# A change to a kernel

A Trainium2 kernel in raw Bass. Each change is traced through the code before it is run; then its result is given, and at the end why.

## The inputs

From the reference program:

~~~python
D_MODEL = 1024
BATCH = 1
SEQ = 1024
DEPTH = 1
MIX_WIDTH = D_MODEL
ATTN_HEAD_DIM = 64
ATTN_WIDTH = MIX_WIDTH // 2
ATTN_HEADS = ATTN_WIDTH // ATTN_HEAD_DIM
ATTN_KV_HEADS = ATTN_HEADS // 4
ATTN_KV_WIDTH = ATTN_KV_HEADS * ATTN_HEAD_DIM
WINDOW = 128
ATTN_BLOCK = 128
HGRN_KEY_DIM = 128
HGRN_WIDTH = MIX_WIDTH - ATTN_WIDTH
HGRN_HEADS = HGRN_WIDTH // HGRN_KEY_DIM
HGRN_VAL_DIM = HGRN_WIDTH // HGRN_HEADS
HGRN_KEY_WIDTH = HGRN_HEADS * HGRN_KEY_DIM
CHUNK = 64
IN_SPLITS = (ATTN_WIDTH, ATTN_KV_WIDTH, ATTN_KV_WIDTH, HGRN_KEY_WIDTH, HGRN_KEY_WIDTH, HGRN_WIDTH, HGRN_WIDTH)
IN_COLS = sum(IN_SPLITS)
IN_OFFSETS = tuple(int(s) for s in np.cumsum(IN_SPLITS)[:-1])
D_FF = ((8 * D_MODEL) // 3 + 255) // 256 * 256
CONV_WIDTH = 3
N_MOD = 6
EPS = 1e-6
POOL_WIDTH = D_MODEL // 2
POOL_WINDOWS = (2, 4, 8, 16)
N_POOL_GROUPS = len(POOL_WINDOWS)
POOL_GROUP_DIM = POOL_WIDTH // N_POOL_GROUPS
DIFF_HEAD_DIM = 64
N_DIFF_HEADS = D_MODEL // (4 * DIFF_HEAD_DIM)
def setup_inputs(seed=0):
    out = dict(first_inputs(seed))
    for name, value in second_inputs(seed + 1).items():
        if name != "x":
            out[name + "_2"] = value
    return out
def setup_inputs(seed=0):
    import zlib
    import numpy as np
    out = dict(_drawn_inputs(seed))
    spreads = {}
    factors = {'mix_norm_g': 3.098,
     'attn_sinks': 64.0,
     'attn_out_g': 9.968,
     'hgrn_lb_logits': 6.619,
     'hgrn_out_g': 5.482,
     'ffn_norm_g': 3.048,
     'conv_b': 8.0,
     'lam_q1_2': 5.934,
     'lam_k1_2': 5.034,
     'lam_q2_2': 64.0,
     'lam_k2_2': 64.0}
    for name, (base, spread) in spreads.items():
        noise = np.random.default_rng([zlib.crc32(name.encode()), seed]).standard_normal(out[name].shape)
        drawn = base * np.exp(spread * noise) if base else spread * noise
        out[name] = jnp.asarray(drawn.astype(out[name].dtype))
    for name, factor in factors.items():
        out[name] = (out[name] * factor).astype(out[name].dtype)
    return out
~~~

## The kernel

This version passes the check below. Parts that the changes do not touch are left out, as marked.

~~~python
import numpy as np
import concourse.bass as bass
from concourse import mybir
from concourse.alu_op_type import AluOpType as ALU
F32 = mybir.dt.float32
F32R = mybir.dt.float32r
U32 = mybir.dt.uint32
ACT = mybir.ActivationFunctionType
AX = mybir.AxisListType
P = 128
D = 1024
T = 1024
KD = D // P
NB = T // P
HALF = 512
QUART = T // 4
FF = 2816
FT = FF // P
FG = FT // 2
EPS = 1e-6
HEADS = 4
DH = 64
WINDOWS = (2, 4, 8, 16)
LEVELS = 7
# ... lines 25 to 28 left out
SLOPE_STEP = 2.0 ** (-8.0 / HEADS)
LAMBDA_INIT = 0.2
T_F, T_Q, T_I, T_G, T_QA, T_KA, T_VA = 0, 4, 8, 12, 16, 20, 21
# ... lines 32 to 35 left out
ADA_CHUNK = 512
ADA_FIRST = 4
# ... lines 38 to 40 left out
NORM_BANK = {0: 3, 1: 3, 2: 2, 3: 3, 4: 2, 5: 3, 6: 0}
# ... lines 42 to 50 left out
C_IDENT, C_AMASK, C_LMASK, C_DIST = 0, 128, 384, 384 + LEVELS * 64
# ... lines 52 to 55 left out
U_POOL = U_FFN1 + 6 * FG
# ... lines 57 to 65 left out
def build(nc, wstream, x_t, ada, cols_d, const_d, sinks_d, lams_d, pool_mix, x_spill, out, upto=99):
# ... lines 67 to 115 left out
    df_ssq = small("df_ssq", 8 * HEADS)
# ... lines 117 to 123 left out
    ada_first = at("ada_first", [P, ADA_FIRST, KD, ADA_CHUNK], F32, A0)
# ... lines 125 to 143 left out
    inv_rms = [xk(f"inv_rms{j}", [P, QUART], F32, 106 - j) for j in range(2)]
    ada_acc4 = wk("ada_acc4", [P, ADA_FIRST, ADA_CHUNK], F32, 4)
# ... lines 146 to 159 left out
    pool_p = xk("pool_p", [P, 4, T], F32, 80)
    pool_s = [xk(f"pool_s{s}", [P, T], F32, 96 + 4 * s) for s in range(2)]
    pool_w = xk("pool_w", [P, 4, P], F32, 104)
    qo = xk("qo", [P, 4, T], F32, 0)
# ... lines 164 to 170 left out
    vt = xk("vt", [P, 4, T], F32, 84)
# ... lines 172 to 176 left out
    ps = [nc.alloc_psum_tensor(f"ps{s}", [P, T], F32) for s in range(4)]
# ... lines 178 to 186 left out
    def sem(name):
        return nc.alloc_semaphore(name)
    class Chain:
        def __init__(self, eng, s):
            self.eng, self.s, self.base, self.n, self.i, self.per = eng, s, 0, 0, None, 0
        def value(self):
            return self.base + self.n if self.i is None else self.i * self.per + (self.base + self.n)
        def step(self, ins):
            ins.then_inc(self.s, 1)
            self.n += 1
        def wait(self, back=0):
            self.eng.wait_ge(self.s, self.value() - back if back else self.value())
        def enter(self, i, per):
            self.base, self.n, self.i, self.per = self.base + self.n, 0, i, per
        def leave(self, trips):
            assert self.n == self.per, (self.n, self.per)
            self.base, self.n, self.i = self.base + self.per * trips, 0, None
    raw_ready = [sem(f"raw_ready{s}") for s in range(2)]
    w_split = sem("w_split")
# ... lines 206 to 212 stand in the diff
                                                            sem("ada_rest_sum"), sem("mod_rest"))
    sq_ready, sq_added, stat_ready, rms_ready, rinv_ready, rb_ready = (
        sem("sq_ready"), sem("sq_added"), sem("stat_ready"), sem("rms_ready"), sem("rinv_ready"), sem("rb_ready"))
    sel_ready = sem("sel_ready")
# ... lines 217 to 219 left out
    f_ready, g_ready, hg_act = sem("f_ready"), sem("g_ready"), sem("hg_act")
    hg_k, hg_b, hg_d, hg_qe, hg_e, hg_qem, hg_kem, hg_p = (
        sem(n) for n in ("hg_k", "hg_b", "hg_d", "hg_qe", "hg_e", "hg_qem", "hg_kem", "hg_p"))
    hg_vs, hg_vt, hg_v, hg_kt, hg_ktok, hg_kv, hg_ss, hg_s, hg_cp, hg_dg, hg_dc, hg_o, hg_sq = (
# ... lines 224 to 230 stand in the diff
    mixed_hi, mixed_ready = sem("mixed_hi"), sem("mixed_ready")
    x_back = sem("x_back")
    out_free = sem("out_free")
    ffn = [{n: sem(f"ffn{b}_{n}") for n in ("conv0", "conv", "silu", "act", "hi", "act_ready", "dn_full",
                                            "dn_free")} for b in (1, 2)]
    fin_x, fin_ms, sg_ready, sg_added = sem("fin_x"), sem("fin_ms"), sem("sg_ready"), sem("sg_added")
    spilled = sem("spilled")
    pl_free, pl_w, pl_pooled, pl_mixed, pl_hi, pl_ready = (
        sem(n) for n in ("pl_free", "pl_w", "pl_pooled", "pl_mixed", "pl_hi", "pl_ready"))
# ... lines 240 to 242 left out
    vd_t, vd_ready, df_qs, df_s, df_m, df_ex, df_a, df_t, df_atr, df_pv, df_oc = (
        sem(n) for n in ("vd_t", "vd_ready", "df_qs", "df_s", "df_m", "df_ex", "df_a", "df_t", "df_atr",
                         "df_pv", "df_oc"))
    df_sq, df_root, df_on, df_ot = (sem(n) for n in ("df_sq", "df_root", "df_on", "df_ot"))
    do_hi_ready, do_ready = sem("do_hi_ready"), sem("do_ready")
    bb_full, bb_free, mx_hi, mx_ready = (sem(n) for n in ("bb_full", "bb_free", "mx_hi", "mx_ready"))
    o2_free, x_back2, post_scaled, post_even, post_odd, tile_sums = (
        sem(n) for n in ("o2_free", "x_back2", "post_scaled", "post_even", "post_odd", "tile_sums"))
# ... lines 251 to 258 stand in the diff
    def _(sp):
        def load_unit(u, s, first=False):
            if not first:
                sp.wait_ge(w_split, 2 * u - 2)
            sp.dma_start(raw[s][:, :], wstream[u, :, :]).then_inc(raw_ready[s], 16)
        def load_ada(j, first=False):
            if not first:
# ... lines 266 to 276 stand in the diff
        with sp.Fori(1, ADA_REST) as i:
            for s in range(2):
                load_unit(2 * i + s, s)
            load_ada(i)
        with sp.Fori(ADA_REST, UPTO.get(upto, UNITS) // 2) as i:
# ... lines 282 to 284 left out
    def _(pool):
# ... lines 286 to 290 left out
        pool.memset(eps[:, :], EPS).then_inc(eps_ready, 1)
        pool.wait_ge(ones_ready, 1)
        def split(u, s, i, first=False):
            pool.wait_ge(raw_ready[s], 16 * i + 16)
            if not first:
                pool.wait_ge(unit_done, u - 1)
# ... lines 297 to 303 left out
        with pool.Fori(1, IN_TILES // 2 + 1) as i:
            for s in range(2):
                split(2 * i + s, s, i)
        with pool.Fori(0, HEADS) as h:
# ... lines 308 to 312 left out
            for lv in range(LEVELS - 1):
                m = P >> (lv + 1)
                dst = d_s[(lv + 1) % 2].rearrange("p (b a m) -> p b a m", a=2, m=m)
# ... lines 316 to 319 left out
                pool.tensor_tensor(dst[:, :, 1, :], b4[:, :, 1, :], mid, ALU.subtract).then_inc(hg_d, 1)
# ... lines 321 to 334 left out
        for k in range(KD - 1):
# ... lines 336 to 338 left out
            else:
                pool.wait_ge(sg_added, k)
                pool.tensor_tensor(sg_sum[:, :], sg_sum[:, :], sg[k % 2][:, :], ALU.add).then_inc(sg_added, 1)
# ... lines 342 to 345 left out
        def post_odd_tiles(m, tmp):
            for k in range(1, KD, 2):
                pool.wait_ge(post_scaled, KD * m + k + 1)
                pool.tensor_tensor(x[:, k, :], x[:, k, :], tmp[k % 2][:, :], ALU.add).then_inc(post_odd, 1)
# ... lines 350 to 353 left out
    def _(pe):
        def unit_tile(ps_out, s, nk, off, hi, lo, first_k=0, start=True, stop=True):
            for k in range(nk):
                wsl = slice(off + k * P, off + (k + 1) * P)
                a, z = start and k == 0, stop and k == nk - 1
                for h in range(2):
                    sl = slice(h * HALF, (h + 1) * HALF)
                    pe.matmul(ps_out[:, sl], w_hi[s][:, wsl], hi[:, first_k + k, sl], start=a, stop=False)
                    pe.matmul(ps_out[:, sl], w_hi[s][:, wsl], lo[:, first_k + k, sl], start=False, stop=False)
                for h in range(2):
                    sl = slice(h * HALF, (h + 1) * HALF)
                    mm = pe.matmul(ps_out[:, sl], w_lo[s][:, wsl], hi[:, first_k + k, sl], start=False, stop=z)
            return mm
        def gemm_pair(i, u0, hi, lo, free):
            for s in range(2):
                pe.wait_ge(w_split, 2 * (2 * i + (u0 + s)) + 2)
                pe.wait_ge(free, 2 * i + (s + 1))
                unit_tile(ps[s], s, KD, 0, hi, lo).then_inc(unit_done, 1)
        def first_pair(u0, hi, lo, ready, count, dst=(ps[0], ps[1])):
            lead = 2
            pe.wait_ge(w_split, 2 * u0 + 2)
            for n in range(KD + lead):
                for s, k in ((0, n), (1, n - lead)):
                    if not 0 <= k < KD:
                        continue
                    if s == 0:
                        pe.wait_ge(ready, count + k + 1)
# ... lines 381 to 383 left out
                    if k == KD - 1:
                        mm.then_inc(unit_done, 1)
        def unit_half(dst, s, hf, hi, lo):
            sl = slice(hf * HALF, (hf + 1) * HALF)
            for k in range(KD):
                wsl = slice(k * P, (k + 1) * P)
                pe.matmul(dst, w_hi[s][:, wsl], hi[:, k, sl], start=(k == 0), stop=False)
                pe.matmul(dst, w_hi[s][:, wsl], lo[:, k, sl], start=False, stop=False)
                mm = pe.matmul(dst, w_lo[s][:, wsl], hi[:, k, sl], start=False, stop=(k == KD - 1))
            return mm
        def gemm(units, u0, hi, lo, free, first=0):
            with pe.Fori(first, units // 2) as i:
                gemm_pair(i, u0, hi, lo, free)
        def branch(u0, hi, lo, full, free):
            with pe.Fori(0, 2) as i:
                for s in range(2):
                    pe.wait_ge(w_split, 2 * (2 * i + (u0 + s)) + 2)
                    for n in range(2):
                        pe.wait_ge(free, 4 * i + (2 * s + n + 1))
                        unit_tile(ps[n], s, 4, n * 4 * P, hi, lo).then_inc(unit_done if n else full, 1)
        def sums(dst, src, start, stop):
            for j in range(4):
                mm = pe.matmul(dst[:, 0:QUART], sel[:, 96 - 32 * j:96 - 32 * j + P], src[:, j * QUART:(j + 1) * QUART],
                               start=start and j == 0, stop=stop and j == 3)
            return mm
        def spread(dst, src):
            for j in range(4):
                mm = pe.matmul(dst[:, j * QUART:(j + 1) * QUART], ident[:, 32 * j:32 * j + 1].broadcast_to([P, P]),
                               src[:, :], start=True, stop=True)
            mm.then_inc(rb_ready, 1)
        def norm(n):
            bank = ps[NORM_BANK[n]]
            pe.wait_ge(sq_added, (KD - 1) * (ADD_RUN[n] + 1))
            sums(bank, sq_sum, True, False)
            pe.wait_ge(sq_ready, KD * (SQ_RUN[n] + 1))
            sums(bank, sq[1], False, True).then_inc(stat_ready, 1)
            pe.wait_ge(rinv_ready, n + 1)
            spread(bank, inv_rms[0])
        def transposes(dst, src, n=NB):
            for j in range(n):
                mm = pe.transpose(dst[:, j * P:(j + 1) * P], src[:, j * P:(j + 1) * P], ident)
            return mm
        pe.wait_ge(ones_ready, 1)
        pe.wait_ge(const_ready, 16)
        pe.wait_ge(sel_ready, 2)
# ... lines 429 to 446 stand in the diff
                mm = pe.matmul(ps[3][:, HALF + n:HALF + n + 1], ada_rest[:, 0, n * P:(n + 1) * P], ones[:, :],
                               start=True, stop=True)
            mm.then_inc(ada_rest_sum, 1)
        first_pair(U_IN, h_hi, h_lo, h_ready, 0)
        ada_chunk(0)
        with pe.Fori(1, ATTN_UNITS // 2) as i:
# ... lines 453 to 456 left out
        transposes(ps[2], xw[:, T_VA, :]).then_inc(va_t, 1)
        def fill(n, f):
# ... lines 459 to 462 left out
            mm.then_inc(unit_done if f % 2 else fill_full, 1)
# ... lines 464 to 519 left out
        with pe.Fori(0, HEADS) as h:
# ... lines 521 to 524 left out
            for n, lv in enumerate(LEVEL_ORDER):
# ... lines 526 to 531 left out
                src = p_s[lv % 3] if lv < LEVELS - 1 else p_next
# ... lines 533 to 556 left out
            for c in range(NB):
                sl = slice(c * P, (c + 1) * P)
# ... lines 559 to 577 left out
        gemm(KD, U_OUT, h_hi, h_lo, out_free, first=1)
# ... lines 579 to 581 left out
        def ffn_phase(f, u0, hready):
            def up(t, k, unit):
                pe.wait_ge(w_split, 2 * unit + 2)
                unit_tile(ps[2 * t + k], k, KD, 0, h_hi, h_lo).then_inc(unit_done, 1)
# ... lines 586 to 616 left out
        pe.wait_ge(rinv_ready, 3)
        spread(ps[2], inv_rms[0])
        pe.wait_ge(rinv_ready, 4)
# ... lines 620 to 623 left out
        gemm(4, U_POOL, h_hi, h_lo, pl_free, first=1)
        gemm(4, U_Q, h_hi, h_lo, q_free)
        pe.wait_ge(pl_w, 16)
# ... lines 627 to 639 left out
        for t in range(4):
            pe.wait_ge(vd_ready, t - 1) if t >= 2 else None
            transposes(ps[t % 2], vt[:, t, :]).then_inc(vd_t, 1)
# ... lines 643 to 654 left out
        def gate_half(h, i):
# ... lines 656 to 660 left out
            mm.then_inc(unit_done if hf else gate_full, 1)
        with pe.Fori(0, HEADS) as h:
            diff_scores(h, 0)
            gate_half(h, 0)
            for i in range(NB):
# ... lines 666 to 672 left out
                if i:
                    pe.wait_ge(df_oc, NB * h + i)
# ... lines 675 to 680 left out
        for h in range(HEADS):
            pe.wait_ge(df_on, h + 1)
            transposes(ps[h], qo[:, h, :]).then_inc(df_ot, 1)
# ... lines 684 to 687 left out
        first_pair(U_OUT2, h_hi, h_lo, mx_ready, 0, dst=(ps[2], ps[3]))
        gemm(KD, U_OUT2, h_hi, h_lo, o2_free, first=1)
        norm(4)
        for k in range(KD):
            tile_sum(5, k)
        pe.wait_ge(rinv_ready, 6)
        spread(ps[NORM_BANK[5]], inv_rms[0])
        if upto < 9:
            return
        ffn_phase(ffn[1], U_FFN2, 3 * KD)
# ... lines 698 to 704 stand in the diff
        def squares(n, src, ready, gain=None):
            root_table()
            for k in range(KD):
                ready(k)
# ... lines 709 to 712 left out
                act.activation(sq[k % 2][:, :], src[:, k, :], ACT.Square).then_inc(sq_ready, 1)
                if gain is not None:
                    if k >= 2:
                        act.wait_ge(sg_added, k - 1)
                    act.activation(sg[k % 2][:, :], src[:, k, :], ACT.Square, scale=gain(k)).then_inc(sg_ready, 1)
        def root(dst, src, bias=eps):
            act.activation(dst[:, :], src[:, 0:QUART], ACT.Sqrt, bias=bias[:, :], scale=1.0 / D).then_inc(rms_ready, 1)
        def norm(n, src, ready):
            squares(n, src, ready)
            act.wait_ge(stat_ready, n + 1)
            root(inv_rms[0], ps[NORM_BANK[n]])
        def norm_split(m, shift=None):
            for k in range(KD):
                act.wait_ge(nrm_scaled, KD * m + k + 1)
                act.activation(h_hi[:, k, :], sq[k % 2][:, :], ACT.Identity,
                               bias=(mod[:, shift + k:shift + k + 1] if shift is not None else 0.0)).then_inc(nrm_hi, 1)
# ... lines 729 to 733 left out
        act.wait_ge(eps_ready, 1)
        norm(0, x, lambda k: act.wait_ge(x_ready[k // 4], 16))
# ... lines 736 to 741 left out
        for s, t in enumerate((T_VA, T_KA)):
            act.wait_ge(unit_done, U_IN + s + 1)
            act.activation(xw[:, t, :], ps[s][:, :], ACT.Identity, bias=col("b_in", t)).then_inc(in_free, 1)
        with act.Fori(1, ATTN_UNITS // 2) as i:
            for s in range(2):
                act.wait_ge(unit_done, 2 * i + (U_IN + s + 1))
                act.wait_ge(cols_ready, 16)
                act.activation(xw[:, 2 * i + (T_QA + s - 2), :], ps[s][:, :], ACT.Identity,
                               bias=colv("b_in")[:, 2 * i + (T_QA + s - 2), :]).then_inc(in_free, 1)
        act.wait_ge(va_t, 1)
        act.activation(va_tok[:, :, :], ps[2][:, :].rearrange("p (n f) -> p n f", n=NB), ACT.Copy).then_inc(at_pt, 1)
        act.sem_inc(fill_used, 1)
        def window(n, first=False):
            lo = P if first else 0
            def exps(j):
                act.wait_ge(at_m, 2 * n + (j + 1))
                for g in range(HEADS):
                    part = at_p[j][:, g * 256 + lo:(g + 1) * 256]
                    act.activation(part, part, ACT.Exp, bias=at_neg[:, 4 * j + g:4 * j + g + 1],
                                   accum_out=at_sum[:, 4 * j + g:4 * j + g + 1])
                act.activation(at_es[:, 4 * j:4 * j + 4], at_es[:, 4 * j:4 * j + 4], ACT.Exp).then_inc(at_e, 1)
            def turned(j):
                act.wait_ge(at_t, 2 * n + (j + 1))
                act.activation(at_pt_s[j][:, 4 * lo:], ps[2][:, 4 * lo:], ACT.Copy).then_inc(at_pt, 1)
            def filled(f):
                s, hf = f // 2, f % 2
                if hf:
                    act.wait_ge(unit_done, 2 * n + (U_IN + ATTN_UNITS + s + 1))
# ... lines 770 to 772 left out
                act.activation(xw[:, 2 * n + s, hf * HALF:(hf + 1) * HALF], half(ps[3], 1), ACT.Identity,
                               bias=colv("b_in")[:, 2 * n + s, :]).then_inc(fill_used, 1)
# ... lines 775 to 789 left out
        for h in range(HEADS):
            act.activation(xw[:, T_F + h, :], xw[:, T_F + h, :], ACT.Identity, scale=one_minus_lb[:, h:h + 1],
                           bias=lb[:, h:h + 1]).then_inc(hg_act, 1)
# ... lines 793 to 800 left out
        act.wait_ge(unit_done, U_IN + IN_TILES)
        act.sem_inc(hg_sq, 1)
        act.sem_inc(hg_e, 1)
        def finish(h):
# ... lines 805 to 807 left out
            for c in range(NB):
                sl = slice(c * P, (c + 1) * P)
                ins = act.activation(hb[:, 14, sl], ps[2][:, sl], ACT.Square, accum_out=hg_part[:, c:c + 1])
            ins.then_inc(hg_sq, 1)
            act.wait_ge(cols_ready, 16)
            act.wait_ge(hg_sq, h + 2)
            act.activation(hg_ssq[:, :].rearrange("p (h c) -> p h c", h=HEADS)[:, h, :], hg_part[:, :],
                           ACT.Copy).then_inc(hg_sum, 1)
        def head(h, first=False):
            act.activation(v_stage, xw[:, T_I + h, :], ACT.Copy).then_inc(hg_vs, 1)
            act.wait_ge(hg_d, 7 * h + 1)
            act.activation(k_e, d_s[0], ACT.Exp).then_inc(hg_e, 1)
            for lv in range(LEVELS - 1):
# ... lines 821 to 826 left out
                if lv == 2:
                    act.wait_ge(hg_vt, h + 1)
                    act.activation(v_tok, ps[0][:, :], ACT.Copy).then_inc(hg_v, 1)
                    act.wait_ge(hg_kt, h + 1)
                    act.activation(k_tok, ps[1][:, :], ACT.Copy).then_inc(hg_ktok, 1)
# ... lines 832 to 839 left out
        for n in range(NB):
            ins = act.activation(half(xw[:, T_KA, :], n % 2).rearrange("p (g f) -> p g f", g=HEADS),
                                 o_blocks[:, n, :, :], ACT.Square, accum_out=at_ssq[:, n:n + 1])
            ins.then_inc(at_sq, 1)
            if n >= 1:
                act.wait_ge(at_sq, n)
        act.wait_ge(fill_used, 4 * NB + 1)
# ... lines 847 to 852 stand in the diff
        act.dma_start(x, x_t).then_inc(x_back, 16)
        act.wait_ge(hg_sum, HEADS)
        act.wait_ge(at_sq, NB)
        act.activation(hg_rms[:, :], hg_ssq[:, :], ACT.Sqrt, bias=eps[:, :], scale=1.0 / P).then_inc(hg_root, 1)
        act.activation(at_rms[:, :], at_ssq[:, :], ACT.Sqrt, bias=eps[:, :], scale=1.0 / (4 * P)).then_inc(hg_root, 1)
        for h in range(HEADS):
            act.wait_ge(hg_done, h + 1)
            act.activation(h_hi[:, 2 * h, :], xw[:, T_G + h, :], ACT.Copy).then_inc(mixed_hi, 1)
            act.wait_ge(at_ot, h + 1)
            act.activation(h_hi[:, 2 * h + 1, :], ps[2 + h % 2][:, :], ACT.Copy, scale=col("attn_g", h)).then_inc(mixed_hi, 1)
        if upto < 4:
            return
        norm(1, x, lambda k: act.wait_ge(out_free, 2 + k + 1))
# ... lines 866 to 868 left out
        def ffn_phase(f, conv, u0):
            def tile(i, t, tail=False):
                act.wait_ge(unit_done, u0 + 2 * t + 1 if tail else 6 * i + (u0 + 4 * t - 1))
                if conv:
                    act.wait_ge(cols_ready, 16)
                    act.activation(conv_u[:, :], ps[2 * t][:, :], ACT.Identity, scale=colv("cw2")[:, 2 * i + t, :],
                                   bias=colv("cb")[:, 2 * i + t, :]).then_inc(f["conv0"], 1)
# ... lines 876 to 880 left out
                if not tail:
                    act.wait_ge(unit_done, 6 * i + (u0 + 2))
                act.activation(act_hi[:, t, :], act_f[:, :], ACT.Copy).then_inc(f["hi"], 1)
            for t in range(2):
                tile(0, t, tail=True)
            with act.Fori(1, FG) as i:
                for t in range(2):
                    tile(i, t)
        ffn_phase(ffn[0], True, U_FFN1)
        squares(2, x, lambda k: act.wait_ge(ffn[0]["dn_free"], 8 * (FG - 1) + k + 1), gain=lambda k: col("final_g", k))
        act.wait_ge(fin_ms, 1)
        root(inv_rms[0], ps[1], eps_sq)
        root(inv_rms[1], ps[0])
# ... lines 894 to 908 stand in the diff
            for s in range(2):
                act.wait_ge(unit_done, 2 * i + (U_Q + s + 1))
                act.wait_ge(spilled, 16)
                act.activation(qo[:, 2 * i + s, :], ps[s][:, :], ACT.Copy, scale=DH ** -0.5).then_inc(q_free, 1)
        for g in range(4):
            act.wait_ge(pl_mixed, g + 1)
            act.activation(br_hi[:, g, :], ps[2 + g % 2][:, :], ACT.Copy, scale=col("pool_scale", g)).then_inc(pl_hi, 1)
        act.wait_ge(q_free, 2 + 4)
        act.sem_inc(ba_free, 2)
        with act.Fori(0, KD // 2) as i:
            for s in range(2):
                if s:
                    act.wait_ge(unit_done, i + (U_BR_A + 1))
                else:
                    act.wait_ge(ba_full, i + 1)
                act.wait_ge(spilled, 16)
                act.activation(gated[:, 2 * i + s, :], ps[s][:, :], ACT.Copy, scale=0.5).then_inc(ba_free, 1)
        if upto < 7:
            return
        act.wait_ge(unit_done, U_BR_A + 4)
        act.wait_ge(ba_free, KD + 2)
        act.sem_inc(kv_free, 2)
        for base_t, dst in ((0, df_kv[:, :, 0, :]), (4, vt)):
            with act.Fori(0, 2) as i:
                for s in range(2):
                    act.wait_ge(unit_done, 2 * i + (U_KV + base_t + s + 1))
                    act.wait_ge(pl_pooled, 4)
                    act.activation(dst[:, 2 * i + s, :], ps[s][:, :], ACT.Copy).then_inc(kv_free, 1)
        for t in range(4):
            act.wait_ge(vd_t, t + 1)
# ... lines 939 to 949 stand in the diff
                                         accum_out=df_sum[:, c:c + 1])
                ins.then_inc(df_ex, 1)
                if i + 1 < NB:
                    act.activation(df_q[:, (i + 1) % 2, :], qo[:, h, (i + 1) * P:(i + 2) * P], ACT.Copy).then_inc(df_qs, 1)
                if i % 2:
                    act.wait_ge(unit_done, 4 * h + (U_GATE + i // 2 + 1))
                else:
                    act.wait_ge(gate_full, 4 * h + (i // 2 + 1))
                act.wait_ge(gate_used, NB * h + (i + 1))
                act.activation(gate_t[i % 2][:, :], half(ps[3], 1), ACT.Tanh, scale=0.5).then_inc(gate_tanh, 1)
# ... lines 960 to 972 stand in the diff
        act.wait_ge(lam_exp, 2)
        for h in range(HEADS):
            act.wait_ge(df_ot, h + 1)
            act.activation(do_hi[:, h, :], ps[h][:, :], ACT.Copy, scale=subln8[:, :]).then_inc(do_hi_ready, 1)
        for n in range(KD):
            act.wait_ge(bb_free, 2 + n + 1)
            act.activation(h_hi[:, n, :], gated[:, n, :], ACT.Copy).then_inc(mx_hi, 1)
        act.wait_ge(mx_ready, KD)
        act.dma_start(x, x_spill).then_inc(x_back2, 16)
        act.sem_inc(o2_free, 2)
        def out2_tile(k):
            act.wait_ge(unit_done, U_OUT2 + k + 1)
            act.activation(y2[:, k, :], ps[k % 2 if k >= 2 else 2 + k][:, :], ACT.Copy).then_inc(o2_free, 1)
            act.wait_ge(o2_free, 2 + k + 1)
        norm(4, y2, out2_tile)
        norm(5, x, lambda k: act.wait_ge(post_odd if k % 2 else post_even, k // 2 + 1))
# ... lines 989 to 992 left out
        norm(6, y_acc, lambda k: act.wait_ge(ffn[1]["dn_free"], 8 * (FG - 1) + k + 1))
        for k in range(KD):
            act.wait_ge(post_odd if k % 2 else post_even, KD // 2 + k // 2 + 1)
            act.dma_start(out[:, k, :], x[:, k, :]).then_inc(stored, 16)
        act.wait_ge(stored, 16 * KD)
    @block.vector
    def _(dve):
        chain = Chain(dve, dve_chain)
        def add_square(n, k):
# ... lines 1002 to 1005 left out
            else:
                dve.wait_ge(sq_added, (KD - 1) * ADD_RUN[n] + k)
                dve.tensor_tensor(sq_sum[:, :], sq_sum[:, :], sq[k % 2][:, :], ALU.add).then_inc(sq_added, 1)
        def norm(n, j=0):
            dve.wait_ge(rms_ready, n + 1)
            dve.reciprocal(inv_rms[j][:, :], inv_rms[j][:, :]).then_inc(rinv_ready, 1)
        def norm_split(m, n, src, gain, shift=None):
            def low(k):
                dve.wait_ge(nrm_hi, KD * m + k + 1)
                if shift is None:
                    ins = dve.tensor_tensor(h_lo[:, k, :], sq[k % 2][:, :], h_hi[:, k, :].bitcast(F32), ALU.subtract)
                else:
                    ins = dve.scalar_tensor_tensor(h_lo[:, k, :], sq[k % 2][:, :], mod[:, shift + k:shift + k + 1],
                                                   h_hi[:, k, :].bitcast(F32), ALU.add, ALU.subtract)
                ins.then_inc(h_ready, 1)
            dve.wait_ge(rb_ready, n + 1)
            for k in range(KD):
                if k >= 2:
                    low(k - 2)
                    dve.wait_ge(h_ready, KD * m + k - 1)
                dve.scalar_tensor_tensor(sq[k % 2][:, :], src[:, k, :], gain(k), ps[NORM_BANK[n]][:, :],
# ... lines 1027 to 1035 stand in the diff
                        ins = dve.tensor_scalar(dst[:, sl], src[:, k, sl], cond[:, 0:1], None, ALU.mult)
                    else:
                        chain.wait(1)
                        ins = dve.scalar_tensor_tensor(dst[:, sl], src[:, k, sl], cond[:, k:k + 1], dst[:, sl],
                                                       ALU.mult, ALU.add)
                    if inc is not None and k == KD - 1 and hh == 1:
                        ins.then_inc(inc, 1)
                    else:
                        chain.step(ins)
# ... lines 1045 to 1058 stand in the diff
        chain.step(dve.tensor_tensor(one_minus_lb[:, :], col("lb0", 0, 4), col("lb1", 0, 4), ALU.subtract))
        chain.step(dve.tensor_tensor_reduce(lams[:, 0:64], lams[:, 0:64], lams[:, 64:128], 1.0, 0.0, ALU.mult,
                                            ALU.add, lam_s[:, 0:1]))
        dve.tensor_tensor_reduce(lams[:, 128:192], lams[:, 128:192], lams[:, 192:256], 1.0, 0.0, ALU.mult,
                                 ALU.add, lam_s[:, 1:2]).then_inc(lam_ready, 1)
        dve.wait_ge(lam_exp, 2)
        chain.step(dve.tensor_scalar(one_minus_lb[:, :], lb[:, :], -1.0, 1.0, ALU.mult, ALU.add))
        chain.step(dve.tensor_tensor(neg_lam[:, :], lam_s[:, 3:4], lam_s[:, 2:3], ALU.subtract))
        chain.step(dve.tensor_scalar(subln8[:, :], col("subln"), 1.0 - LAMBDA_INIT, None, ALU.mult))
        chain.wait()
        chain.step(dve.tensor_scalar(neg_lam[:, :], neg_lam[:, :], -LAMBDA_INIT, None, ALU.add))
# ... lines 1070 to 1072 left out
        def ada_products(j):
            dve.wait_ge(ada_rest_ready, 16 * j + 16)
            ada_sum(ada_rest[:, 0, :], ada_rest, ada_rest_acc)
        def ada_mod(j):
            dve.wait_ge(ada_rest_sum, j + 1)
            dve.tensor_tensor(mod_v[:, j, :], ps[3][:, HALF:HALF + 4], ada_b_v[:, j, :], ALU.add).then_inc(mod_rest, 1)
        ada_products(0)
        ada_mod(0)
        with dve.Fori(1, ATTN_UNITS // 2) as i:
# ... lines 1082 to 1149 left out
        dve.wait_ge(unit_done, U_IN + IN_TILES)
# ... lines 1151 to 1157 left out
        def copy_scores(h, n):
# ... lines 1159 to 1167 left out
            dst = s_t.rearrange("p (c b a m) -> p c b a m", c=NB, a=2, m=m)[:, :, :, 1, :]
            msk = lmask[:, lv, :].rearrange("p (a b m) -> p a b m", a=1, m=m).broadcast_to([P, NB, P // (2 * m), m])
            dat = score_bank(n).rearrange("p (c b m) -> p c b m", c=NB, m=m)
            dve.copy_predicated(dst, msk, dat).then_inc(hg_cp, 1)
# ... lines 1172 to 1178 left out
        def state_step(h, c):
# ... lines 1180 to 1184 left out
            ins = dve.scalar_tensor_tensor(state[:, (c + 1) * P:(c + 2) * P], state[:, c * P:(c + 1) * P],
                                           chunk_decay[:, c:c + 1], ps[2][:, c * P:(c + 1) * P], ALU.mult, ALU.add)
            if c == NB - 2:
                ins.then_inc(hg_ss, 1)
# ... lines 1189 to 1192 left out
        def decays(h, ahead=0):
            dve.tensor_tensor_scan(b_c, resets, xw[:, (T_LN + ahead) + h, :], 0.0, ALU.mult, ALU.add).then_inc(hg_b, 1)
# ... lines 1195 to 1274 left out
        for n in range(KD):
            dve.wait_ge(unit_done, U_OUT + n + 1)
            dve.scalar_tensor_tensor(x[:, n, :], ps[n % 2][:, :], gate_m[:, n:n + 1], x[:, n, :],
                                     ALU.mult, ALU.add).then_inc(out_free, 1)
# ... lines 1279 to 1284 left out
        def ffn_phase(f, conv, u0, last_norm, residual):
            def product(i, t, first=False):
                u, v = ps[2 * t], ps[2 * t + 1]
                if conv:
# ... lines 1289 to 1292 left out
                    dve.scalar_tensor_tensor(conv_u[:, 2:], u[:, 0:T - 2], colv("cw0")[:, 2 * i + t, :],
                                             conv_u[:, 2:], ALU.mult, ALU.add).then_inc(f["conv"], 1)
                dve.wait_ge(f["silu"], 2 * i + (t + 1))
                dve.wait_ge(unit_done, u0 + 2 * t + 2 if first else 6 * i + (u0 + 4 * t))
# ... lines 1297 to 1303 left out
            def down(i, unit, last=False):
                for n in range(KD):
                    if n % 4 == 3:
                        dve.wait_ge(unit_done, unit + (n // 4 + 1))
# ... lines 1308 to 1332 left out
        dve.tensor_tensor(ps[1][:, 0:QUART], ps[1][:, 0:QUART], inv_rms[0][:, :], ALU.add).then_inc(fin_ms, 1)
# ... lines 1334 to 1337 left out
        for k in range(KD):
            dve.scalar_tensor_tensor(x[:, k, :], x[:, k, :], col("final_g", k), ps[3][:, :], ALU.mult,
                                     ALU.mult).then_inc(fin_x, 1)
        if upto < 6:
            return
        dve.wait_ge(pl_free, 2 + 4)
        for g, w in enumerate(WINDOWS):
            p = pool_p[:, g, :]
            src = p
            if g:
                dve.wait_ge(pl_pooled, g)
            for r in range(g + 1):
                sh = 1 << r
                dst = pool_s[r % 2]
# ... lines 1352 to 1354 left out
                src = dst
# ... lines 1356 to 1360 left out
            dve.scalar_tensor_tensor(pool_d[:, g, 16:], src[:, 16:], 1.0 / w, p[:, 16:], ALU.mult,
# ... lines 1362 to 1369 left out
        bias = const[:, C_DIST:C_DIST + T]
        dve.sem_inc(gate_used, 2)
        def diff_out(h, i):
            dve.wait_ge(df_pv, NB * h + (i + 1))
            dve.tensor_scalar(qo[:, h, i * P:(i + 1) * P], ps[3][:, 0:P], df_rec[:, 0:1], None,
                              ALU.mult).then_inc(df_oc, 1)
        def diff_head(h, gate):
            for i in range(NB):
# ... lines 1378 to 1382 left out
                chain.step(dve.memset(df_ratio[:, :], 0.0))
                for c in range(2):
                    chain.step(dve.tensor_tensor_reduce(df_e[c][:, 0:nk], ps[c][:, 0:nk], bias[:, T - nk:T], 1.0,
                                                        -3e38, ALU.add, ALU.max, df_max[:, c:c + 1]))
# ... lines 1387 to 1391 left out
                if i:
                    dve.wait_ge(df_oc, NB * h + i)
                chain.step(dve.reciprocal(df_rec[:, :], df_sum[:, :]))
                chain.wait()
                chain.step(dve.scalar_tensor_tensor(df_ratio[:, :], df_rec[:, 1:2], df_sum[:, 0:1], neg_lam[:, :],
                                                    ALU.mult, ALU.mult))
                chain.wait()
                dve.scalar_tensor_tensor(df_e[0][:, 0:nk], df_e[1][:, 0:nk], df_ratio[:, :], df_e[0][:, 0:nk],
# ... lines 1400 to 1408 stand in the diff
        def gate_b_tile(n, hf, t):
            return dve.tensor_scalar(gate_b[:, n - KD, hf * HALF:(hf + 1) * HALF], t[:, :], 1.0, None, ALU.add)
        for first, gate in ((0, gate_a), (HEADS // 2, gate_b_tile)):
            with dve.Fori(first, first + HEADS // 2) as h:
# ... lines 1413 to 1424 stand in the diff
        for h in range(HEADS):
            o_h = qo[:, h, :].rearrange("p (n f) -> p n f", n=NB)
            dve.tensor_tensor(o_h, o_h, df_rinv[:, NB * h:NB * h + NB].rearrange("p (n a) -> p n a", a=1)
                              .broadcast_to([P, NB, P]), ALU.mult).then_inc(df_on, 1)
# ... lines 1429 to 1439 left out
        for n in range(KD):
            if n % 2:
                dve.wait_ge(unit_done, U_BR_B + n // 2 + 1)
            else:
                dve.wait_ge(bb_full, n // 2 + 1)
            chain.step(dve.scalar_tensor_tensor(mix_t[n % 2][:, :], ps[n % 2][:, :], 0.5, gate_b[:, n, :], ALU.mult,
                                                ALU.mult))
            chain.wait()
            dve.tensor_tensor(gated[:, n, :], gated[:, n, :], mix_t[n % 2][:, :], ALU.add).then_inc(bb_free, 1)
# ... lines 1449 to 1451 left out
        def post(m, n, y, gain, tmp):
            def add(k):
                dve.wait_ge(post_scaled, KD * m + k + 1)
                dve.tensor_tensor(x[:, k, :], x[:, k, :], tmp[k % 2][:, :], ALU.add).then_inc(post_even, 1)
            dve.wait_ge(rb_ready, n + 1)
            for k in range(KD):
                if k >= 2:
                    dve.wait_ge(post_odd if k % 2 else post_even, KD // 2 * m + k // 2)
                dve.scalar_tensor_tensor(tmp[k % 2][:, :], y[:, k, :], col(gain, k), ps[NORM_BANK[n]][:, :],
                                         ALU.mult, ALU.mult).then_inc(post_scaled, 1)
                if k % 2:
                    add(k - 1)
# ... lines 1464 to 1510 left out
def kernel(**inputs):
# ... lines 1512 to 1549 left out
    args = {k: nc.dram_tensor(k, a.shape, mybir.dt.from_np(a.dtype), kind="ExternalInput").ap()
            for k, a in arrays.items()}
    args["x_spill"] = nc.dram_tensor("x_spill", (P, KD, T), F32, kind="Internal").ap()
    args["out"] = nc.dram_tensor("out", (P, KD, T), F32, kind="ExternalOutput").ap()
# ... lines 1554 to 1557 left out
~~~

## The check

Each version is built for the chip and then run in the instruction-level simulator with its race detector on. The run must end, and the outputs must be finite and agree with the reference within bounds. A version can fail by a data race, a semaphore race, a deadlock, NaN or inf, wrong values, a read of memory that it has not written, or a refusal by the build. The simulator fills memory that was never written with NaN and refuses most reads of bytes that still belong to an earlier tile. The race detector takes semaphore waits and drains, with what follows from them, as order. Queue order serves between TensorE's matmuls and transposes, except in the row-tile case below; on another engine it does not order a compute instruction's write after an earlier compute instruction's read, whatever the distance. It also counts as data races, when nothing orders them, two engines on one PSUM bank and 32-partition quadrant, reads included; two matmuls from different row tiles of one tiling mode into one bank and quadrant; and two Pool instructions in which different Q7 cores both read or both write the same 16 partitions, the cores being counted from each operand's start partition. A wait on an engine's compute instruction covers its earlier compute instructions. Most reads of SBUF or PSUM bytes last written under another tensor's name are refused, padding included.

## Change 1, to the kernel above

~~~diff
--- before.py
+++ after.py
@@ -206,7 +206,7 @@
     unit_done = sem("unit_done")
     cols_ready, const_ready = sem("cols_ready"), sem("const_ready")
     x_ready = [sem(f"x_ready{j}") for j in range(2)]
-    ada_first_ready = [sem(f"ada_first_ready{j}") for j in range(ADA_FIRST)]
+    ada_first_ready = [[sem(f"ada_first_ready{j}_{q}") for q in range(2)] for j in range(ADA_FIRST)]
     cond_ready, ones_ready, eps_ready = sem("cond_ready"), sem("ones_ready"), sem("eps_ready")
     ada_first_acc, ada_first_sum, mod_first = sem("ada_first_acc"), sem("ada_first_sum"), sem("mod_first")
     ada_rest_ready, ada_rest_acc, ada_rest_sum, mod_rest = (sem("ada_rest_ready"), sem("ada_rest_acc"),
@@ -224,7 +224,7 @@
         sem(n) for n in ("hg_vs", "hg_vt", "hg_v", "hg_kt", "hg_ktok", "hg_kv", "hg_ss", "hg_s", "hg_cp", "hg_dg",
                          "hg_dc", "hg_o", "hg_sq"))
     hg_sum, hg_root, hg_inv, hg_on, hg_ot, hg_done = (sem(n) for n in ("hg_sum", "hg_root", "hg_inv", "hg_on", "hg_ot", "hg_done"))
-    va_t, va_ready = sem("va_t"), sem("va_ready")
+    va_t = sem("va_t")
     at_q, at_s, at_m, at_e, at_t, at_pt, at_o, at_done = (
         sem(n) for n in ("at_q", "at_s", "at_m", "at_e", "at_t", "at_pt", "at_o", "at_done"))
     at_sq, at_on, at_ot = sem("at_sq"), sem("at_on"), sem("at_ot")
@@ -251,8 +251,8 @@
     lam_ready, lam_exp = sem("lam_ready"), sem("lam_exp")
     lam_loaded, sinks_loaded = sem("lam_loaded"), sem("sinks_loaded")
     y_zero = sem("y_zero")
-    fin_out, stored = sem("fin_out"), sem("stored")
-    dve_chain, act_chain, pool_chain = sem("dve_chain"), sem("act_chain"), sem("pool_chain")
+    stored = sem("stored")
+    dve_chain = sem("dve_chain")
     block_cm = nc.Block()
     block = block_cm.__enter__()
     @block.sync
@@ -266,11 +266,12 @@
                 sp.wait_ge(ada_rest_sum, j)
             sp.dma_start(ada_rest[:, :, :], ada[ADA_FIRST + j, :, :, :]).then_inc(ada_rest_ready, 16)
         sp.dma_start(cols[:, :], cols_d).then_inc(cols_ready, 16)
+        for j in range(2):
+            sp.dma_start(x[:, 4 * j:4 * j + 4, :], x_t[:, 4 * j:4 * j + 4, :]).then_inc(x_ready[j], 16)
         for j in range(ADA_FIRST):
-            sp.dma_start(ada_first[:, j, :, :], ada[j, :, :, :]).then_inc(ada_first_ready[j], 16)
-            if j >= ADA_FIRST - 2:
-                h = j - (ADA_FIRST - 2)
-                sp.dma_start(x[:, 4 * h:4 * h + 4, :], x_t[:, 4 * h:4 * h + 4, :]).then_inc(x_ready[h], 16)
+            for q in range(2):
+                sp.dma_start(ada_first[:, j, 4 * q:4 * q + 4, :], ada[j, :, 4 * q:4 * q + 4, :]).then_inc(
+                    ada_first_ready[j][q], 16)
         for s in range(2):
             load_unit(s, s, first=True)
         load_ada(0, first=True)
@@ -429,18 +430,16 @@
         def tile_sum(n, k):
             pe.wait_ge(sq_ready, KD * SQ_RUN[n] + k + 1)
             sums(ps[NORM_BANK[n]], sq[k % 2], k == 0, k == KD - 1).then_inc(tile_sums if k < KD - 1 else stat_ready, 1)
-        for k in range(KD // 2):
+        for k in range(KD):
             tile_sum(0, k)
+        pe.wait_ge(rinv_ready, 1)
+        spread(ps[NORM_BANK[0]], inv_rms[0])
         for j in range(16):
             if j % 4 == 0:
                 pe.wait_ge(ada_first_acc, j // 4 + 1)
             mm = pe.matmul(ps[2][:, j:j + 1], ada_acc4[:, j // 4, (j % 4) * P:(j % 4 + 1) * P], ones[:, :],
                            start=True, stop=True)
         mm.then_inc(ada_first_sum, 1)
-        for k in range(KD // 2, KD):
-            tile_sum(0, k)
-        pe.wait_ge(rinv_ready, 1)
-        spread(ps[NORM_BANK[0]], inv_rms[0])
         def ada_chunk(j):
             pe.wait_ge(ada_rest_acc, j + 1)
             for n in range(4):
@@ -698,7 +697,6 @@
         norm(6)
     @block.scalar
     def _(act):
-        chain = Chain(act, act_chain)
         def root_table():
             act.wait_ge(eps_ready, 1)
             act.activation(warm[:, :], eps[:, :], ACT.Sqrt)
@@ -847,6 +845,7 @@
         act.activation(xw[:, T_G:T_G + 4, :], xw[:, T_G:T_G + 4, :], ACT.Silu).then_inc(hg_act, 1)
         with act.Fori(1, HEADS) as h:
             head(h)
+        root_table()
         finish(HEADS - 1)
         if upto < 3:
             return
@@ -894,15 +893,14 @@
         norm_split(2)
         if upto < 6:
             return
-        act.wait_ge(fin_x, KD)
-        act.dma_start(x_spill, x).then_inc(spilled, 16)
-        act.dma_start(pool_w[:, :, :], pool_mix).then_inc(pl_w, 16)
         act.sem_inc(pl_free, 2)
-        with act.Fori(0, 2) as i:
-            for s in range(2):
-                act.wait_ge(unit_done, 2 * i + (U_POOL + s + 1))
-                act.wait_ge(eps_ready, 1)
-                act.activation(pool_p[:, 2 * i + s, :], ps[s][:, :], ACT.Copy).then_inc(pl_free, 1)
+        for t in range(4):
+            act.wait_ge(unit_done, U_POOL + t + 1)
+            act.activation(pool_p[:, t, :], ps[t % 2][:, :], ACT.Copy).then_inc(pl_free, 1)
+            if t == 1:
+                act.wait_ge(fin_x, KD)
+                act.dma_start(x_spill, x).then_inc(spilled, 16)
+                act.dma_start(pool_w[:, :, :], pool_mix).then_inc(pl_w, 16)
         act.wait_ge(pl_free, 2 + 4)
         act.sem_inc(q_free, 2)
         with act.Fori(0, 2) as i:
@@ -939,11 +937,16 @@
             act.activation(df_kv[:, t, 1, :], ps[t % 2][:, :], ACT.Copy).then_inc(vd_ready, 1)
         act.wait_ge(vd_t, 4)
         act.sem_inc(gate_tanh, 1)
+        def diff_square(h, i):
+            return act.activation(inv_rms[0][:, 0:P], qo[:, h, i * P:(i + 1) * P], ACT.Square,
+                                  accum_out=df_ssq[:, :].rearrange("p (h c) -> p h c", h=HEADS)[:, h, i:i + 1])
         with act.Fori(0, HEADS) as h:
             act.activation(df_k[:, :], df_kv[:, h, 0, :], ACT.Copy)
             act.activation(df_q[:, 0, :], qo[:, h, 0:P], ACT.Copy).then_inc(df_qs, 1)
             for i in range(NB):
                 nk = (i + 1) * P
+                if i:
+                    act.wait_ge(df_sq, (NB - 1) * h + (i - 1))
                 act.wait_ge(df_m, NB * h + (i + 1))
                 for c in range(2):
                     ins = act.activation(df_e[c][:, 0:nk], df_e[c][:, 0:nk], ACT.Exp, bias=df_neg[:, c:c + 1],
@@ -960,13 +963,16 @@
                 act.wait_ge(df_t, NB * h + (i + 1))
                 act.activation(df_at[:, 0:i + 1, :], ps[2][:, 0:nk].rearrange("p (n f) -> p n f", f=P),
                                ACT.Copy).then_inc(df_atr, 1)
+                if i:
+                    act.wait_ge(eps_ready, 1)
+                    act.wait_ge(df_oc, NB * h + i)
+                    diff_square(h, i - 1).then_inc(df_sq, 1)
+        root_table()
         act.wait_ge(df_oc, NB * HEADS)
-        for h in range(2, HEADS):
-            for i in range(NB):
-                sl = slice(i * P, (i + 1) * P)
-                ins = act.activation(vt[:, h, sl], qo[:, h, sl], ACT.Square, accum_out=df_ssq[:, NB * h + i:NB * h + i + 1])
-        ins.then_inc(df_sq, 1)
-        act.wait_ge(df_sq, 2)
+        for h in range(HEADS):
+            act.wait_ge(df_sq, (NB - 1) * HEADS + h)
+            diff_square(h, NB - 1).then_inc(df_sq, 1)
+        act.wait_ge(df_sq, NB * HEADS)
         act.activation(df_rms[:, :], df_ssq[:, :], ACT.Sqrt, bias=eps[:, :], scale=1.0 / P).then_inc(df_root, 1)
         if upto < 8:
             return
@@ -1027,9 +1033,11 @@
                                          ALU.mult, ALU.mult).then_inc(nrm_scaled, 1)
             low(KD - 2)
             low(KD - 1)
-        def ada_sum(dst, src, inc=None):
+        def ada_sum(dst, src, inc=None, ready=None):
             w = ADA_CHUNK // 2
             for k in range(KD):
+                if ready is not None and k % 4 == 0:
+                    dve.wait_ge(ready[k // 4], 16)
                 for hh in range(2):
                     sl = slice(hh * w, (hh + 1) * w)
                     if k == 0:
@@ -1045,14 +1053,14 @@
         dve.wait_ge(cols_ready, 16)
         dve.wait_ge(cond_ready, 1)
         for j in range(ADA_FIRST):
-            dve.wait_ge(ada_first_ready[j], 16)
-            ada_sum(ada_acc4[:, j, :], ada_first[:, j, :, :], ada_first_acc)
+            ada_sum(ada_acc4[:, j, :], ada_first[:, j, :, :], ada_first_acc, ready=ada_first_ready[j])
+            if j == 1:
+                norm(0)
         dve.wait_ge(ada_first_sum, 1)
         chain.step(dve.tensor_tensor(mod[:, 0:16], ps[2][:, 0:16], col("ada_b", 0, 16), ALU.add))
         chain.wait()
         dve.scalar_tensor_tensor(gain_m[:, :], mod[:, M_SCALE:M_SCALE + 8], 1.0, col("mix_g", 0, 8), ALU.add,
                                  ALU.mult).then_inc(mod_first, 1)
-        norm(0)
         dve.wait_ge(mod_first, 1)
         norm_split(0, 0, x, lambda k: gain_m[:, k:k + 1], M_SHIFT)
         dve.wait_ge(lam_loaded, 16)
@@ -1400,9 +1408,9 @@
                                          ALU.mult, ALU.add).then_inc(df_a, 1)
                 dve.wait_ge(gate_tanh, NB * h + (i + 2))
                 gate(4 * h + i // 2, i % 2, gate_t[i % 2]).then_inc(gate_used, 1)
-            chain.step(dve.tensor_scalar(bias, bias, SLOPE_STEP, None, ALU.mult))
             diff_out(h, NB - 1)
             dve.wait_ge(df_oc, NB * h + NB)
+            chain.step(dve.tensor_scalar(bias, bias, SLOPE_STEP, None, ALU.mult))
         def gate_a(n, hf, t):
             sl = slice(hf * HALF, (hf + 1) * HALF)
             return dve.scalar_tensor_tensor(gated[:, n, sl], t[:, :], 1.0, gated[:, n, sl], ALU.add, ALU.mult)
@@ -1413,12 +1421,6 @@
                 chain.enter(h - first, 5 * NB + 1)
                 diff_head(h, gate)
                 chain.leave(HEADS // 2)
-        for h in range(2):
-            for i in range(NB):
-                sl = slice(i * P, (i + 1) * P)
-                ins = dve.tensor_tensor_reduce(vt[:, h, sl], qo[:, h, sl], qo[:, h, sl], 1.0, 0.0, ALU.mult, ALU.add,
-                                               df_ssq[:, NB * h + i:NB * h + i + 1])
-        ins.then_inc(df_sq, 1)
         dve.wait_ge(df_root, 1)
         chain.step(dve.reciprocal(df_rinv[:, :], df_rms[:, :]))
         chain.wait()
~~~

### Trace

1. Hunks in order.
   - `ada_first_ready` becomes 4 x 2 semaphores.
   - `va_ready`, `fin_out`, `act_chain` and `pool_chain` are dropped.
   - SP loads `x` first, then `ada_first` in halves of four k.
   - PE runs all eight `tile_sum(0, k)` and the `spread` into `ps[3]` before the 16 matmuls into `ps[2]`.
   - ACT loses `chain` and gains `root_table()` before `finish(HEADS - 1)`.
   - The pool copies are unrolled, with the `x` spill and `pool_w` load after t = 1.
   - `diff_square` joins the head loop, with scratch `inv_rms[0]`, output `df_ssq` and semaphore `df_sq`; a tail follows the loop.
   - `ada_sum` gains `ready`, and DVE `norm(0)` moves after j = 1.
   - The `bias` scaling moves behind the `df_oc` wait.
   - The DVE square block goes.

2. Semaphore names. Four are removed and four added, so the total is unchanged against the 256 of the Trainium skill's overview. No printed ACT or Pool line uses `chain`, `va_ready` or `fin_out`. Omitted lines cannot be checked.

3. `ada_first` halves. For j = 0, q = 0 fills k 0..3 and q = 1 fills k 4..7. DVE waits `ready[0]` at k = 0 and `ready[1]` at k = 4, each for 16. Each semaphore carries one DMA, so no partial completions of two DMAs mix. For j = 3 the same holds. `chain.wait(1)` at k = 1, hh = 0 covers (0,0). At hh = 1 it covers (0,1), because one more step has been counted. At k = 7 the hh = 0 result is stepped and hh = 1 increments `ada_first_acc`. PE waits on that later instruction, which covers the earlier one.

4. Does the new PE order cycle? `tile_sum(0, k)` needs `sq_ready` k + 1, which needs `x_ready` and buffer release through earlier tile sums. DVE finishes `ada_sum` for j = 0 and 1, then runs `norm(0)` to give `rinv_ready` 1, and PE spreads. None of these needs the later `ada_first_acc` 4. PE then takes j = 0..15, waiting for 1, 2, 3, 4. DVE waits `ada_first_sum` only after j = 3. There is no cycle.

5. PSUM there. `spread` overwrites `ps[3]` columns 0:256 after ACT read them, ordered by `rms_ready`, then `rinv_ready`. DVE reads `ps[3]` only after `rb_ready` 1. The 16 sums go to `ps[2]`, a separate tensor. `ada_chunk(0)` reuses `ps[3]` after `first_pair`, whose last wait is for eight `h_ready`, so DVE's reads are over.

6. Memory there. `inv_rms[0]` is now written while `ada_first` chunks 2 and 3 are alive; earlier, all four were consumed first. Do the two overlap? `ada_first` is 4 * 8 * 512 * 4 = 65,536 bytes at `A0`, and `inv_rms[0]` is at xk 106. The definitions of `A0` and `xk` are left out, so no overlap is shown. The `h_hi` writes still follow all of `ada_sum`.

7. `root_table()` writes only `warm` and reads `eps`. The last `warm` write was in the first norm, and many self-waits such as `act.wait_ge(hg_sq, h + 2)` stand between. The next is in `norm(1)`, after `act.wait_ge(at_sq, NB)` and the `out_free` waits, whose producers depend on later ACT instructions. The Trainium skill puts copy in every table set as filler. Loads are placed where needed, so values are unaffected.

8. Pool copies. `pl_free` is 2 at the start. t = 0 waits `U_POOL + 1` and makes 3; t = 1 makes 4; t = 2 and 3 make 5 and 6. PE's pair i = 1 waits for 3 and 4. The final waits for 6 agree. Does `fin_x` wait on anything from ACT after this point? Formerly ACT waited for it before any `pl_free` increment, so it depended on none. Units `U_POOL` and `U_POOL + 1` need no `pl_free` of 3, so t = 0 and 1 proceed.

9. `pool_p` (xk 80..96) is now written before `fin_x`. Could it overlap `x`? In the former order the `pool_p` writes also lacked a wait on `spilled`, while the DMA read `x`. An overlap would already have raced, and that version passed, so they are disjoint. The other operands of the `fin_x` loop are `ps[3]` and `col`. `pool_w` at 104..106 touches `inv_rms[1]` at 105, but its DMA still follows `fin_x`, hence the spread that read it. `qo` still waits `spilled`.

10. `df_sq` counts. Head h = 0: i = 1 waits 0 and its square makes 1; i = 4 waits 3 and makes 4; i = 7 waits 6 and makes 7. Head 1, i = 1 waits 7. Head 3 ends at 28. The tail waits 28, 29, 30, 31 and reaches 32, then waits 32 before the root. Each write of the shared scratch is therefore ordered after its predecessor, and ACT alone increments. The 28 + 4 squares fill all 32 columns of `df_ssq`.

11. Is each `qo` slice ready? The square (h, i - 1) waits `df_oc` at `NB * h + i`. DVE itself waits for that value before `df_a` of iteration i, so no cycle arises. Later `df_on` writes to `qo` follow `df_root`, which follows all squares. The scratch `inv_rms[0]` is rewritten before `norm(4)` reads it. Whether a live attention buffer shares xk 106 is in omitted lines. The output `[:, h, i:i + 1]` is one fp32 per partition at a register offset. `hg_ssq[:, h, :]` shows that form for a main output, not for an accumulator output. The Trainium skill does not say that such an offset is refused.

12. `bias`. The last reads are the reductions of i = 7, followed by the chain waits and the `df_oc` wait, so the write after them is ordered. The next head's reductions read `bias`. Formerly `df_oc`, incremented by the later `diff_out`, covered the scaling; now the scaling follows that wait. Is a wait left before the read? The head of the next iteration is left out, and between it and the read stands only `chain.step(dve.memset(df_ratio[:, :], 0.0))`. The Trainium skill's VectorE page warns about directly consecutive reads after writes, and reports that a semaphore or one intervening DVE op removes the staleness. The memset is such an op. The check's stated queue rule names writes after earlier reads "whatever the distance"; it does not name this case. Steps per head remain 5 * 8 + 1 = 41, matching `per`.

13. Weighing. Counts, banks and producers close in steps 3 to 5, 8 and 10. The riskiest access is the `bias` read of the next head: if the omitted lines hold no chain wait and the detector rejects it, a data race comes first. Possibly an omitted wait stands against that. The scratch address is a smaller risk. No printed line proves a fault, so the forecast is a narrow pass.

Verdict before the run: it passes the check (chance of passing: 60 in 100).

### Result

The version passed the check.

## Why change 1 passed

A near version failed with a semaphore race:

~~~text
SemaphoreRace: DVE (I-6059) waits for semaphore $108 ada_first_ready0 >= 16, which can be met by SP (I-154) (incremented it to 16) and also by SP (I-155) (incremented it to 32): on hardware the wait may pass after either.
~~~

From that version to this one (the hunks that bear on the fault; 11 others are left out):

~~~diff
--- before.py
+++ after.py
@@ -207,5 +207,5 @@
     cols_ready, const_ready = sem("cols_ready"), sem("const_ready")
     x_ready = [sem(f"x_ready{j}") for j in range(2)]
-    ada_first_ready = [sem(f"ada_first_ready{j}") for j in range(ADA_FIRST)]
+    ada_first_ready = [[sem(f"ada_first_ready{j}_{q}") for q in range(2)] for j in range(ADA_FIRST)]
     cond_ready, ones_ready, eps_ready = sem("cond_ready"), sem("ones_ready"), sem("eps_ready")
     ada_first_acc, ada_first_sum, mod_first = sem("ada_first_acc"), sem("ada_first_sum"), sem("mod_first")
@@ -272,5 +272,5 @@
             for q in range(2):
                 sp.dma_start(ada_first[:, j, 4 * q:4 * q + 4, :], ada[j, :, 4 * q:4 * q + 4, :]).then_inc(
-                    ada_first_ready[j], 16)
+                    ada_first_ready[j][q], 16)
         for s in range(2):
             load_unit(s, s, first=True)
@@ -1031,5 +1038,5 @@
             for k in range(KD):
                 if ready is not None and k % 4 == 0:
-                    dve.wait_ge(ready, 4 * k + 16)
+                    dve.wait_ge(ready[k // 4], 16)
                 for hh in range(2):
                     sl = slice(hh * w, (hh + 1) * w)
~~~

The easiest place to break is the split `ada_first` load. Each chunk now arrives by two DMAs, and `ada_sum` starts on k 0..3 before k 4..7 must be there. Here every half has its own semaphore: SP increments `ada_first_ready[j][q]` by 16 once, and DVE runs `dve.wait_ge(ready[k // 4], 16)` at k = 0 and k = 4. Eight semaphores, one DMA each, so only the half about to be read can meet a wait.

The near version put both DMAs of a chunk on `ada_first_ready[j]` and waited `4 * k + 16`, that is 16 and then 32. Its message names the first wait: `ada_first_ready0 >= 16` "can be met by SP (I-154)" and "also by SP (I-155)". The deciding rule is in the message and in the Trainium skill's DMA page: 16 engines finish independently, and two DMAs in flight on one semaphore can fill each other's count, so 16 need not mean that the first half landed. The page reports stale data from this on trn2. The near version was not run on a chip.

The earlier `norm(0)` also holds: its inputs need no `ada_first_acc`, and PE spreads into `ps[3]` while the sums go to `ps[2]`.

The trace in hindsight. The forecast was right. Step 3 decided it: "Each semaphore carries one DMA, so no partial completions of two DMAs mix." Step 13 nevertheless ranked the `bias` read as riskiest.

Step 7 is false where it puts the next `warm` write "after `act.wait_ge(at_sq, NB)` and the `out_free` waits": `squares` calls `root_table()` before `ready(k)`, so the `out_free` waits come later. `act.wait_ge(hg_sum, HEADS)` stands before that write and covers the added one, since the last `hg_sum` increment follows it.

Steps 6, 11 and 12 rested on left-out lines: the address of `inv_rms[0]`, live buffers beside it, and waits before the next head's `bias` read. The pass settles these, and step 11's doubt about the register-offset `accum_out`, for the checker.

To carry over. When one DMA load is split so that the consumer starts on the first part, check that each part in flight has its own semaphore; a wait for 16 on a shared one can be met by increments of the other part.
